# Splitting the HGRN2 diagonal and level score matmuls into 64-key column halves on TensorE

A Trainium2 kernel in raw Bass, reviewed for correctness before it was run.

## The reference

~~~python
import jax, jax.numpy as jnp
from jax import lax
import numpy as np
D_MODEL = 1024
BATCH = 1
SEQ = 512
DEPTH = 1
CHUNK = 64
EPS = 1e-6
GMLP_BLOCK = 128
GMLP_GROUPS = 4
GMLP_GROUP_DIM = 128
GMLP_WIDTH = GMLP_GROUPS * GMLP_GROUP_DIM
HG_HEADS = 8
HG_DK = 128
HG_DV = D_MODEL // HG_HEADS
HG_WIDTH = HG_HEADS * HG_DK
HG_VWIDTH = HG_HEADS * HG_DV
N_BRANCH = 2
D_FF = 4 * D_MODEL
IN_SPLITS = (GMLP_WIDTH, GMLP_WIDTH, HG_WIDTH, HG_WIDTH, HG_VWIDTH, HG_VWIDTH, D_MODEL, D_MODEL)
IN_COLS = sum(IN_SPLITS)
def rmsnorm(x, g):
    xf = x.astype(jnp.float32)
    y = xf * lax.rsqrt(jnp.mean(xf * xf, axis=-1, keepdims=True) + EPS)
    return (y * g.astype(jnp.float32)).astype(x.dtype)
def layernorm(x, g, b):
    xf = x.astype(jnp.float32)
    mu = jnp.mean(xf, axis=-1, keepdims=True)
    xc = xf - mu
    y = xc * lax.rsqrt(jnp.mean(xc * xc, axis=-1, keepdims=True) + EPS)
    return (y * g.astype(jnp.float32) + b.astype(jnp.float32)).astype(x.dtype)
def chunk_causal_mask(n):
    c = jnp.arange(n) // CHUNK
    return c[None, :] <= c[:, None]
def gmlp_branch(zu, zv, ln_g, ln_b, w_s, b_s):
    B, S, _ = zu.shape
    nb = S // GMLP_BLOCK
    u = jax.nn.gelu(zu, approximate=False)
    v = layernorm(jax.nn.gelu(zv, approximate=False), ln_g, ln_b)
    v = v.reshape(B, nb, GMLP_BLOCK, GMLP_GROUPS, GMLP_GROUP_DIM)
    w = jnp.where(chunk_causal_mask(GMLP_BLOCK)[None], w_s, 0).astype(v.dtype)
    mixed = jnp.einsum('gqp,bnpgc->bnqgc', w, v) + b_s.T.astype(v.dtype)[None, None, :, :, None]
    return u * mixed.reshape(B, S, GMLP_WIDTH)
def hgrn2_lower_bounds(lb_param):
    p = jax.nn.softmax(lb_param.astype(jnp.float32), axis=0)
    return jnp.cumsum(p, axis=0) - p[0]
def hgrn2_chunkwise(q, k, v, log_f):
    B, S, H, DK = q.shape
    DV = v.shape[-1]
    nc = S // CHUNK
    def to_chunks(t):
        return t.reshape(B, nc, CHUNK, H, t.shape[-1]).transpose(1, 0, 3, 2, 4)
    tri = jnp.tril(jnp.ones((CHUNK, CHUNK), dtype=bool))[:, :, None]
    def step(state, inp):
        qb, kb, vb, gb = inp
        cum = jnp.cumsum(gb, axis=2)
        o_inter = jnp.einsum('bhtk,bhkv->bhtv', qb * jnp.exp(cum), state)
        rel = cum[:, :, :, None, :] - cum[:, :, None, :, :]
        decay = jnp.exp(jnp.where(tri, rel, -jnp.inf))
        scores = jnp.einsum('bhtk,bhsk,bhtsk->bhts', qb, kb, decay)
        o_intra = jnp.einsum('bhts,bhsv->bhtv', scores, vb)
        last = cum[:, :, -1:, :]
        k_dec = kb * jnp.exp(last - cum)
        state = state * jnp.exp(last[:, :, 0, :])[..., None] + jnp.einsum('bhsk,bhsv->bhkv', k_dec, vb)
        return state, o_inter + o_intra
    state0 = jnp.zeros((B, H, DK, DV), jnp.float32)
    _, out = lax.scan(step, state0, (to_chunks(q), to_chunks(k), to_chunks(v), to_chunks(log_f)))
    return out.transpose(1, 0, 3, 2, 4).reshape(B, S, H, DV)
def hgrn2_branch(zq, zf, zi, zo, lb, layer_idx, norm_g):
    B, S, _ = zq.shape
    dt = zq.dtype
    zf32 = zf.astype(jnp.float32)
    if layer_idx == 0:
        log_f = jax.nn.log_sigmoid(zf32)
        k = jax.nn.sigmoid(-zf32)
    else:
        f = lb[None, None, :] + (1.0 - lb[None, None, :]) * jax.nn.sigmoid(zf32)
        log_f = jnp.log(f)
        k = 1.0 - f
    q = jax.nn.silu(zq.astype(jnp.float32))
    heads = lambda t, d: t.reshape(B, S, HG_HEADS, d)
    o = hgrn2_chunkwise(heads(q, HG_DK), heads(k, HG_DK),
                        heads(zi.astype(jnp.float32), HG_DV), heads(log_f, HG_DK))
    o = rmsnorm(o, norm_g) * jax.nn.silu(heads(zo.astype(jnp.float32), HG_DV))
    return o.reshape(B, S, HG_VWIDTH).astype(dt)
def first_inputs(seed: int = 0) -> dict:
    key = jax.random.key(seed)
    ks = jax.random.split(key, 16)
    n = jax.random.normal
    f32 = jnp.float32
    return {
        "x": n(ks[0], (BATCH, SEQ, D_MODEL), f32),
        "w_in": n(ks[1], (DEPTH, D_MODEL, IN_COLS), f32) * D_MODEL ** -0.5,
        "gmlp_ln_g": 1.0 + 0.05 * n(ks[2], (DEPTH, GMLP_WIDTH), f32),
        "gmlp_ln_b": 0.02 * n(ks[3], (DEPTH, GMLP_WIDTH), f32),
        "gmlp_ws": n(ks[4], (DEPTH, GMLP_GROUPS, GMLP_BLOCK, GMLP_BLOCK), f32) * GMLP_BLOCK ** -0.5,
        "gmlp_bs": 1.0 + 0.05 * n(ks[5], (DEPTH, GMLP_GROUPS, GMLP_BLOCK), f32),
        "w_up_a": n(ks[6], (DEPTH, GMLP_WIDTH, D_MODEL), f32) * GMLP_WIDTH ** -0.5,
        "hg_lb": 0.5 * n(ks[7], (DEPTH, HG_WIDTH), f32),
        "hg_norm_g": 1.0 + 0.05 * n(ks[8], (DEPTH, HG_DV), f32),
        "w_up_b": n(ks[9], (DEPTH, HG_VWIDTH, D_MODEL), f32) * HG_VWIDTH ** -0.5,
        "w_out": n(ks[10], (DEPTH, D_MODEL, D_MODEL), f32) * D_MODEL ** -0.5,
        "norm_mix": 1.0 + 0.05 * n(ks[11], (DEPTH, D_MODEL), f32),
        "norm_ffn": 1.0 + 0.05 * n(ks[12], (DEPTH, D_MODEL), f32),
        "w_ff1": n(ks[13], (DEPTH, D_MODEL, D_FF), f32) * D_MODEL ** -0.5,
        "w_ff2": n(ks[14], (DEPTH, D_FF, D_MODEL), f32) * (0.5 * D_FF ** -0.5),
        "final_norm": 1.0 + 0.05 * n(ks[15], (D_MODEL,), f32),
    }
def first_block(x, w_in, gmlp_ln_g, gmlp_ln_b, gmlp_ws, gmlp_bs, w_up_a, hg_lb, hg_norm_g,
              w_up_b, w_out, norm_mix, norm_ffn, w_ff1, w_ff2, final_norm):
    split_points = [int(s) for s in np.cumsum(IN_SPLITS)[:-1]]
    lower_bounds = hgrn2_lower_bounds(hg_lb)
    for l in range(DEPTH):
        h = rmsnorm(x, norm_mix[l])
        proj = h @ w_in[l]
        zu, zv, zq, zf, zi, zo, g_a, g_b = jnp.split(proj, split_points, axis=-1)
        y_a = gmlp_branch(zu, zv, gmlp_ln_g[l], gmlp_ln_b[l], gmlp_ws[l], gmlp_bs[l]) @ w_up_a[l]
        y_b = hgrn2_branch(zq, zf, zi, zo, lower_bounds[l], l, hg_norm_g[l]) @ w_up_b[l]
        mix = jax.nn.sigmoid(g_a) * y_a + jax.nn.sigmoid(g_b) * y_b
        x = x + mix @ w_out[l]
        h = rmsnorm(x, norm_ffn[l])
        x = x + jnp.square(jax.nn.relu(h @ w_ff1[l])) @ w_ff2[l]
    return rmsnorm(x, final_norm)
DEPTH_2 = 2
N_A = DEPTH_2 // 2
N_B = DEPTH_2 - N_A
N_HEADS = 16
HEAD_DIM = D_MODEL // N_HEADS
CONV_W = 3
D_FF_2 = 2816
Q_BLOCK = 128
def rmsnorm_2(x, g):
    xf = x.astype(jnp.float32)
    y = xf * lax.rsqrt(jnp.mean(xf * xf, axis=-1, keepdims=True) + EPS)
    return (y * g).astype(x.dtype)
def causal_dwconv(u, w):
    width = w.shape[0]
    s = u.shape[1]
    up = jnp.pad(u, ((0, 0), (width - 1, 0), (0, 0)))
    return sum(up[:, i:i + s] * w[i] for i in range(width))
def short_conv_mixer(xn, w_in, conv_w, w_out):
    proj = xn @ w_in
    b, c, h = jnp.split(proj, 3, axis=-1)
    u = causal_dwconv(c * h, conv_w)
    return (b * u) @ w_out
def conv_ffn(xn, w_up, conv_w, w_down):
    up = xn @ w_up
    a, g = jnp.split(up, 2, axis=-1)
    a = causal_dwconv(a, conv_w)
    return (jax.nn.silu(a) * g) @ w_down
def forgetting_attention(q, k, v, c):
    bsz, nh, s_len, hd = q.shape
    nb = s_len // Q_BLOCK
    scale = hd ** -0.5
    qb = q.reshape(bsz, nh, nb, Q_BLOCK, hd).transpose(2, 0, 1, 3, 4)
    cb = c.reshape(bsz, nh, nb, Q_BLOCK).transpose(2, 0, 1, 3)
    kpos = jnp.arange(s_len)
    def one_block(args):
        q_i, c_i, i = args
        s = jnp.einsum('bhqd,bhkd->bhqk', q_i, k, preferred_element_type=jnp.float32) * scale
        s = s + c_i[..., None] - c[:, :, None, :]
        qpos = i * Q_BLOCK + jnp.arange(Q_BLOCK)
        s = jnp.where(kpos[None, :] <= qpos[:, None], s, -jnp.inf)
        p = jax.nn.softmax(s, axis=-1)
        return jnp.einsum('bhqk,bhkd->bhqd', p.astype(v.dtype), v)
    o = lax.map(one_block, (qb, cb, jnp.arange(nb)))
    return o.transpose(1, 0, 3, 2, 4).reshape(bsz, s_len, nh * hd)
def second_inputs(seed: int = 0) -> dict:
    key = jax.random.key(seed)
    ks = jax.random.split(key, 17)
    f32 = jnp.float32
    out_scale = (2 * DEPTH_2) ** -0.5
    def nrm(k, shape, scale):
        return jax.random.normal(k, shape, f32) * scale
    def gain(k, shape):
        return 1.0 + 0.02 * jax.random.normal(k, shape, f32)
    x = nrm(ks[0], (BATCH, SEQ, D_MODEL), 1.0)
    attn_norm = gain(ks[1], (DEPTH_2, D_MODEL))
    ffn_norm = gain(ks[2], (DEPTH_2, D_MODEL))
    a_w_in = nrm(ks[3], (N_A, D_MODEL, 3 * D_MODEL), D_MODEL ** -0.5)
    a_conv = nrm(ks[4], (N_A, CONV_W, D_MODEL), CONV_W ** -0.5)
    a_w_out = nrm(ks[5], (N_A, D_MODEL, D_MODEL), out_scale * D_MODEL ** -0.5)
    kv_norm = gain(ks[6], (D_MODEL,))
    w_kvf = jnp.concatenate([
        nrm(ks[7], (D_MODEL, 2 * D_MODEL), D_MODEL ** -0.5),
        nrm(ks[8], (D_MODEL, N_HEADS), 0.1 * D_MODEL ** -0.5),
    ], axis=1)
    b_f = jax.random.uniform(ks[9], (N_HEADS,), f32, 1.0, 6.0)
    k_norm = gain(ks[10], (HEAD_DIM,))
    b_w_qg = nrm(ks[11], (N_B, D_MODEL, 2 * D_MODEL), D_MODEL ** -0.5)
    q_norm = gain(ks[12], (N_B, HEAD_DIM))
    b_w_out = nrm(ks[13], (N_B, D_MODEL, D_MODEL), out_scale * D_MODEL ** -0.5)
    ffn_w_up = nrm(ks[14], (DEPTH_2, D_MODEL, 2 * D_FF_2), D_MODEL ** -0.5)
    ffn_conv = nrm(ks[15], (DEPTH_2, CONV_W, D_FF_2), CONV_W ** -0.5)
    ffn_w_down = nrm(ks[16], (DEPTH_2, D_FF_2, D_MODEL), out_scale * D_FF_2 ** -0.5)
    return {"x": x, "attn_norm": attn_norm, "ffn_norm": ffn_norm,
            "a_w_in": a_w_in, "a_conv": a_conv, "a_w_out": a_w_out,
            "kv_norm": kv_norm, "w_kvf": w_kvf, "b_f": b_f, "k_norm": k_norm,
            "b_w_qg": b_w_qg, "q_norm": q_norm, "b_w_out": b_w_out,
            "ffn_w_up": ffn_w_up, "ffn_conv": ffn_conv, "ffn_w_down": ffn_w_down}
def second_block(x, attn_norm, ffn_norm, a_w_in, a_conv, a_w_out, kv_norm, w_kvf, b_f,
              k_norm, b_w_qg, q_norm, b_w_out, ffn_w_up, ffn_conv, ffn_w_down):
    bsz, s_len, d = x.shape
    k = v = c = None
    for l in range(DEPTH_2):
        if l < N_A:
            xn = rmsnorm_2(x, attn_norm[l])
            x = x + short_conv_mixer(xn, a_w_in[l], a_conv[l], a_w_out[l])
        else:
            if l == N_A:
                h = rmsnorm_2(x, kv_norm)
                kvf = h @ w_kvf
                k_s = kvf[..., :d].reshape(bsz, s_len, N_HEADS, HEAD_DIM)
                v_s = kvf[..., d:2 * d].reshape(bsz, s_len, N_HEADS, HEAD_DIM)
                f_logit = (kvf[..., 2 * d:] + b_f).astype(jnp.float32)
                k = rmsnorm_2(k_s, k_norm).transpose(0, 2, 1, 3)
                v = v_s.transpose(0, 2, 1, 3)
                c = jnp.cumsum(jax.nn.log_sigmoid(f_logit), axis=1).transpose(0, 2, 1)
            j = l - N_A
            xn = rmsnorm_2(x, attn_norm[l])
            qg = xn @ b_w_qg[j]
            q = rmsnorm_2(qg[..., :d].reshape(bsz, s_len, N_HEADS, HEAD_DIM), q_norm[j])
            q = q.transpose(0, 2, 1, 3)
            o = forgetting_attention(q, k, v, c)
            o = o * jax.nn.sigmoid(qg[..., d:])
            x = x + o @ b_w_out[j]
        xn = rmsnorm_2(x, ffn_norm[l])
        x = x + conv_ffn(xn, ffn_w_up[l], ffn_conv[l], ffn_w_down[l])
    return x
def setup_inputs(seed=0):
    out = dict(first_inputs(seed))
    for name, value in second_inputs(seed + 1).items():
        if name != "x":
            out[name + "_2"] = value
    return out
def reference(
    x, w_in, gmlp_ln_g, gmlp_ln_b, gmlp_ws, gmlp_bs, w_up_a, hg_lb, hg_norm_g, w_up_b, w_out,
    norm_mix, norm_ffn, w_ff1, w_ff2, final_norm, attn_norm_2, ffn_norm_2, a_w_in_2, a_conv_2,
    a_w_out_2, kv_norm_2, w_kvf_2, b_f_2, k_norm_2, b_w_qg_2, q_norm_2, b_w_out_2, ffn_w_up_2,
    ffn_conv_2, ffn_w_down_2,
):
    x = first_block(
        x, w_in, gmlp_ln_g, gmlp_ln_b, gmlp_ws, gmlp_bs, w_up_a, hg_lb, hg_norm_g, w_up_b,
        w_out, norm_mix, norm_ffn, w_ff1, w_ff2, final_norm,
    )
    return second_block(
        x, attn_norm_2, ffn_norm_2, a_w_in_2, a_conv_2, a_w_out_2, kv_norm_2, w_kvf_2, b_f_2,
        k_norm_2, b_w_qg_2, q_norm_2, b_w_out_2, ffn_w_up_2, ffn_conv_2, ffn_w_down_2,
    )
_drawn_inputs = setup_inputs
def setup_inputs(seed=0):
    import zlib
    import numpy as np
    out = dict(_drawn_inputs(seed))
    spreads = {}
    factors = {'gmlp_ln_g': 3.265,
     'gmlp_ln_b': 8.0,
     'gmlp_bs': 2.757,
     'hg_norm_g': 2.942,
     'attn_norm_2': 3.383,
     'ffn_norm_2': 5.384,
     'kv_norm_2': 28.985,
     'k_norm_2': 31.997,
     'q_norm_2': 27.439}
    for name, (base, spread) in spreads.items():
        noise = np.random.default_rng([zlib.crc32(name.encode()), seed]).standard_normal(out[name].shape)
        drawn = base * np.exp(spread * noise) if base else spread * noise
        out[name] = __import__('jax').numpy.asarray(drawn.astype(out[name].dtype))
    for name, factor in factors.items():
        out[name] = (out[name] * factor).astype(out[name].dtype)
    return out
~~~

## The kernel before

This version passed the check below.

Parts that the change does not touch are left out, as marked.

~~~python
from contextlib import ExitStack, contextmanager
import numpy as np
import concourse.bass as bass
from concourse import mybir
P = 128
SEQ = 512
D = 1024
DT = D // P
GROUPS = 4
HEADS_H = 8
D_FF1 = 4 * D
FF1_CHUNKS = D_FF1 // D
D_FF2 = 2816
FF2_TILES = D_FF2 // P
FF2_CHUNKS = (8, 8, 6)
HEADS_A = 16
HEAD_DIM = 64
EPS = 1e-6
BLK = SEQ // P
HALVES = (64, 32, 16, 8, 4, 2, 1)
LEVELS = len(HALVES)
NEG = -1e30
EXP_AND_LOG = 6
ARENA = 17328
RING = 3
FEED = 2
FILL = {0: [("zu", i) for i in range(4)], 8: [("gb", 6), ("gb", 7), ("upa", 0), ("upa", 1), ("upa", 2)]}
# ... lines 28 to 31 left out
ORDER = [("zv", i) for i in range(4)]
# ... lines 33 to 40 left out
AT = {key: i for i, key in enumerate(ORDER)}
START = {name: i for (name, n), i in AT.items() if n == 0}
N_PANELS = len(ORDER)
LEVEL_GROUPS = ((0, 1), (2, 3), (4, 5), (6,))
GROUPS_L = len(LEVEL_GROUPS)
CONST_COLS, LATE_COLS, PARAM_COLS = {}, {}, {}
# ... lines 47 to 51 left out
N_CONST = _at
LATE = _at = CONST_COLS["reset"][0]
# ... lines 54 to 56 left out
N_LATE = _at - LATE
# ... lines 58 to 64 left out
N_PARAM = _at
# ... lines 66 to 78 left out
def build(nc, xT, panels, const, late, param, rows, ws, outT):
    F, R, BF = mybir.dt.float32, mybir.dt.float32r, mybir.dt.bfloat16
    ALU, AX = mybir.AluOpType, mybir.AxisListType
    ACT = mybir.ActivationFunctionType
    ctx = ExitStack()
    with ctx:
        def sb(name, shape, dt=F):
            return ctx.enter_context(nc.sbuf_tensor(name, shape, dt))
        def sem(name):
            return ctx.enter_context(nc.semaphore(name))
# ... lines 89 to 96 left out
        A, B = (a_hi, a_lo), (b_hi, b_lo)
# ... lines 98 to 131 left out
        used[0] = after_ln
        qk = take(2 + LEVELS, SEQ)
        first_sq = qk[:, 0:DT, :]
        z, za, g, cum, cum_r = take(SEQ), take(SEQ), take(SEQ), take(SEQ), take(SEQ)
        q, k, vT, silu_o = take(SEQ), take(SEQ), take(SEQ), take(2, SEQ)
# ... lines 137 to 158 left out
        OFF_P = [0, 128, 384, 768]
        OFF_T = [0, 5 * P, 8 * P, 4 * P]
# ... lines 161 to 168 left out
        ps = ctx.enter_context(nc.psum_tensor("ps", [P, 8, SEQ], F))
# ... lines 170 to 221 left out
        S = START
        SCORES = {(0, 3): (2, 0), (0, 2): (3, 0), (0, 0): (3, 384), (0, 1): (4, 0),
                  (1, 3): (5, 0), (1, 2): (6, 0), (1, 0): (6, 384), (1, 1): (7, 0)}
        SCORE_ORDER = [(side, b) for b in (3, 2, 0, 1) for side in (0, 1)]
        SOFTMAX_ORDER = [(side, b) for side in (0, 1) for b in (3, 2, 0, 1)]
        SCORES_BEFORE = (1, 5, 5, 7, 7, 7, 7, 8)
        MAXIMA_BEFORE = (1, 3, 3, 4, 5, 7, 7, 8)
        TURNED = [(2, [(0, 0, 0)]), (3, [(0, 3, 0), (0, 1, P)]), (5, [(1, 0, 0)]), (6, [(1, 3, 0), (1, 1, P)]),
                  (7, [(0, 2, 0), (1, 2, 2 * P)])]
        def half_of(side):
            return slice(side * HEAD_DIM, (side + 1) * HEAD_DIM)
        @block.sync
        def _(sp):
# ... lines 235 to 273 left out
        def _(act):
# ... lines 275 to 301 left out
            def square_x(s, m):
                if s > 0 or m >= 2:
                    act.wait_ge(summed, 8 * s + m - 1)
                nc.scalar.activation(squares[:, m % 2, :], x[:, m, :], ACT.Square).then_inc(squared, 1)
            def split_x(m, name, to):
                split(to[0][:, m, :], x[:, m, :], gain(name, m)).then_inc(x_high, 1)
            load_exp_and_log()
            act.wait_ge(param_in, 16)
# ... lines 310 to 337 left out
            def head(h, a):
# ... lines 339 to 373 left out
                if h is not None:
                    act.wait_ge(q_arg, h + 1)
                    nc.scalar.activation(za[:, :], za[:, :], ACT.Exp).then_inc(q_sig, 1)
                    act.wait_ge(spans_done, h * 3 + 1)
                    nc.scalar.activation(qk[:, 0, :], qk[:, 0, :], ACT.Exp).then_inc(decays_done, 1)
                high(p + 5)
                if h in (3, 4):
                    split_gmlp((0, 1) if h == 3 else (2, 3))
                if h is not None:
                    act.wait_ge(spans_done, h * 3 + 2)
                    nc.scalar.activation(qk[:, 2:6, :], qk[:, 2:6, :], ACT.Exp).then_inc(decays_done, 1)
                if a is not None:
                    act.wait_ge(o_made, a + 1)
                    nc.scalar.activation(o_sq[:, :], ps[:, 7, :], ACT.Square).then_inc(o_squared, 1)
                if h is not None:
                    act.wait_ge(spans_done, h * 3 + 3)
                    nc.scalar.activation(qk[:, 6:, :], qk[:, 6:, :], ACT.Exp).then_inc(decays_done, 1)
                    nc.scalar.activation(qk[:, 1, :], cum[:, :], ACT.Exp)
                    nc.scalar.activation(chunk_decay[:, :], cum[:, P - 1:SEQ:P], ACT.Exp).then_inc(decays_done, 1)
                fill = FILL[h] if h is not None else FILL[HEADS_H][4:]
# ... lines 394 to 416 left out
            for m in range(DT):
# ... lines 418 to 420 left out
                split(a_hi[:, m, :], y[:, m, :]).then_inc(hid_high, 1)
            def residual(p0, s, name, to):
                for m in range(DT):
                    high(p0 + m + FEED)
                    act.wait_ge(evicted, p0 + m + 1)
                    square_x(s, m)
                    split_x(m, name, to)
            residual(S["out1"], S_FFN, "norm_ffn", B)
            def ff1_up(ch):
# ... lines 430 to 493 left out
            def root_k(m):
                if m > 0:
                    act.wait_ge(k_normed, m)
                root(R_K + m, ps[:, 7, :], 1.0 / HEAD_DIM, k_inv[:, :])
            act.wait_ge(late_in, 16)
            split(halves_r, c("halves")).then_inc(halves_made, 1)
# ... lines 500 to 526 left out
            def softmax(a):
                for (side, b), before in zip(SOFTMAX_ORDER, MAXIMA_BEFORE):
                    bk, at = SCORES[side, b]
                    act.wait_ge(maxed, a * 2 * BLK + before)
                    nc.scalar.activation(prob[side][:, OFF_P[b]:OFF_P[b] + P * (b + 1)], ps[:, bk, at:at + P * (b + 1)],
                                         ACT.Exp, bias=row_neg[:, side * BLK + b:side * BLK + b + 1],
                                         accum_out=row_sum[:, side * BLK + b:side * BLK + b + 1]).then_inc(exped, 1)
            def copy_prob(a):
# ... lines 535 to 538 left out
                nc.scalar.copy(prob_t[:, :, OFF_T[2]:], ps[:, 7, :].rearrange("p (s n) -> p s n", s=2)).then_inc(copied_even, 1)
            def pair(m, a):
                p = S["qg"] + 2 * m if m is not None else None
                if a is not None:
                    softmax(a)
                if m is not None:
# ... lines 545 to 549 left out
                    high(p + FEED + 1)
                    root(R_Q + m, ps[:, 4, :], 1.0 / HEAD_DIM, q_inv[:, :])
                if a is not None:
                    copy_prob(a)
# ... lines 554 to 563 left out
            for m in range(DT):
                pair(m, m - 1 if m > 0 else None)
            high(S["out3"] + FEED)
            pair(None, DT - 1)
            for m in range(DT):
                if m > 0:
# ... lines 570 to 575 left out
        def _(dve):
# ... lines 577 to 590 left out
            def sum_squares(s, m):
# ... lines 592 to 601 left out
                else:
                    dve.wait_ge(summed, 8 * s + m)
                    v.tensor_tensor(sum_sq[:, :], sum_sq[:, :], squares[:, m % 2, :], ALU.add).then_inc(summed, 1)
            def low_x(n, m, name, to):
                dve.wait_ge(x_high, 8 * n + m + 1)
                v.scalar_tensor_tensor(to[1][:, m, :], x[:, m, :], gain(name, m), to[0][:, m, :].bitcast(F),
                                       ALU.mult, ALU.subtract).then_inc(x_low, 1)
            def low_hid(count, m, src, to):
                dve.wait_ge(hid_high, count)
                v.tensor_tensor(to[1][:, m, :], src, to[0][:, m, :].bitcast(F),
                                ALU.subtract).then_inc(hid_low, 1)
            def residual(p0, s, n, name, to):
                for m in range(DT):
                    wait_made(p0 + m)
# ... lines 616 to 618 left out
                    if s is not None:
                        sum_squares(s, m)
                    low_x(n, m, name, to)
            v.memset(scores[:, :, :], 0.0).then_inc(scores_clear, 1)
            dve.wait_ge(param_in, 16)
# ... lines 624 to 636 left out
            def gmlp_bias():
                dve.wait_ge(ws_summed, 1)
                for gr in range(GROUPS):
                    at = slice(gr * P, (gr + 1) * P)
                    steps.done(v.scalar_tensor_tensor(mix_bias[:, at], ps[:, 7, at], gain("ln_b", gr), rows_sb[:, at],
                                                      ALU.mult, ALU.add))
                steps.wait()
# ... lines 644 to 662 left out
            def take_levels(gr, a):
# ... lines 664 to 666 left out
                masks = c("levels").bitcast(mybir.dt.uint8)
                for at, n in enumerate(LEVEL_GROUPS[gr]):
                    half = HALVES[n]
                    got = ps[:, 4 + gr % 2, at * 2 * P:(at + 1) * 2 * P]
                    if n == 0:
                        by_chunk = got.rearrange("p (j c n) -> p j c n", j=BLK // 2, c=2)
                        to = scores[:, :, half:P].rearrange("p (j c) n -> p j c n", c=2)
                        v.tensor_copy(to[0:half, :, 0, :], by_chunk[0:half, :, 0, :])
                        ins = v.tensor_copy(to[half:P, :, 1, :], by_chunk[half:P, :, 1, :])
                    else:
                        dst = scores[:, :, :].rearrange("p b (s t h) -> p b s t h", t=2, h=half)[:, :, :, 1, :]
# ... lines 678 to 698 left out
            def key_order(buf, first, across, half, column=1):
                steps = [[across, 2], [2 * half, SEQ // (4 * half)], [column, half]]
                return bass.AP(buf.tensor, buf.offset + first, [buf.ap[0]] + steps)
            def turn_back():
                for i, part in enumerate((even, odd_back)):
# ... lines 704 to 706 left out
            def span(n):
                if n == 0:
                    last = bass.AP(cum_r.tensor, cum_r.offset + P - 1, [cum_r.ap[0], [P + 1, 2], [P, 2], [0, P]])
                    return v.tensor_tensor(qk[:, 0, :].rearrange("p (c j n) -> p c j n", c=2, j=2), last,
                                           cum_k.rearrange("p (c j n) -> p c j n", c=2, j=2), ALU.subtract)
                half = HALVES[n - 1]
                lv = qk[:, 1 + n, :]
                cu = cum[:, :].rearrange("p (b s h) -> p b s h", s=2, h=half)
                v.tensor_tensor(key_order(lv, 0, half, half), key_order(cum_r, half - 1, SEQ // 2 + 1, half, 0),
# ... lines 716 to 719 left out
            def decay_queries(tiles):
                for n in tiles:
                    half = HALVES[n - 1]
                    lv = qk[:, 1 + n, SEQ // 2:SEQ].rearrange("p (s h) -> p s h", h=half)
                    qv = q[:, :].rearrange("p (b s h) -> p b s h", s=2, h=half)[:, :, 1, :]
                    v.tensor_tensor(lv, lv, qv, ALU.mult).then_inc(queries_decayed, 1)
# ... lines 726 to 733 left out
            def head(h, a):
# ... lines 735 to 819 left out
                if h is not None:
                    dve.wait_ge(decays_done, h * 4 + 4)
                    v.tensor_tensor(qk[:, 1, :], qk[:, 1, :], q[:, :], ALU.mult).then_inc(queries_decayed, 1)
                else:
                    fill_out(p + 3)
# ... lines 825 to 966 left out
            v.scalar_tensor_tensor(logit_a, logit, -1.0, logit, ALU.mult, ALU.max).then_inc(l_abs, 1)
            v.tensor_scalar(q_gain[:, :], gain("q_norm"), HEAD_DIM ** -0.5, None, ALU.mult)
            dve.wait_ge(late_in, 16)
            v.tensor_copy(gm_lo[:, :, :].rearrange("p g (h n) -> p (g h) n", n=P),
# ... lines 971 to 975 left out
            def forget_rows():
                dve.wait_ge(forget_high, 1)
                dve.wait_ge(log_done, 1)
                for r in (slice(32, 64), slice(96, 128)):
                    ins = v.tensor_tensor(forget[r, :], log_c[r, :], forget[r, :].bitcast(F), ALU.subtract)
                ins.then_inc(forget_done, 1)
            def maxima(a):
                for (side, b), before in zip(SOFTMAX_ORDER, SCORES_BEFORE):
                    bk, at = SCORES[side, b]
                    dve.wait_ge(scored, a * 2 * BLK + before)
                    v.tensor_reduce(row_neg[:, side * BLK + b:side * BLK + b + 1], ps[:, bk, at:at + P * (b + 1)],
                                    AX.X, ALU.max, negate=True).then_inc(maxed, 1)
            def scale_prob(a, side):
                dve.wait_ge(exped, a * 2 * BLK + (side + 1) * BLK)
                of = slice(side * BLK, (side + 1) * BLK)
                link(v.reciprocal(row_inv[:, of], row_sum[:, of]))
                for b in range(BLK):
                    at = prob[side][:, OFF_P[b]:OFF_P[b] + P * (b + 1)]
                    v.tensor_scalar(at, at, row_inv[:, side * BLK + b:side * BLK + b + 1], None,
                                    ALU.mult).then_inc(scaled, 1)
            def copy_prob(a):
                for side in range(2):
                    dve.wait_ge(turned_p, a * len(TURNED) + 2 * side + 2)
                    v.tensor_copy(prob_t[:, side, SEQ:2 * SEQ], ps[:, 6 if side else 3, :]).then_inc(copied_odd, 1)
            def pair(m, a):
                p = S["qg"] + 2 * m if m is not None else None
                if a is not None:
# ... lines 1003 to 1012 left out
                if a is not None:
                    copy_prob(a)
                if m is not None:
                    wait_root(R_Q + m)
                    v.scalar_tensor_tensor(q_n[:, :], q_raw[:, :], q_gain[:, :], q_inv[:, :],
                                           ALU.mult, ALU.mult).then_inc(q_normed, 1)
                    if m == 0:
                        forget_rows()
                    scale_out(gate[:, m % 2, :], p + 1).then_inc(evicted, 1)
                if a is not None:
                    dve.wait_ge(gate_done, a + 1)
                    dve.wait_ge(attended, a + 1)
                    v.tensor_tensor(o_all[:, :], ps[:, 4, :], gate[:, a % 2, :], ALU.mult).then_inc(attn_read, 1)
                if m is not None:
                    dve.wait_ge(gate_log, m + 1)
                    v.scalar_tensor_tensor(gate_l[:, :], gate[:, m % 2, :], 0.0, gate_l[:, :], ALU.min,
                                           ALU.subtract).then_inc(gate_arg, 1)
                if m is None:
                    low_hid(a + (HID_ATTN + 1), a, o_all[:, :], B)
            for m in range(DT):
                pair(m, m - 1 if m > 0 else None)
            pair(None, DT - 1)
            residual(S["out3"], S_FFN1, X_FFN1, "ffn_1", A)
            ffn(1)
        @block.tensor
        def _(pe):
            def product(p, hi, lo, tiles=DT, ready=None, done=None, part=None):
                j = p % RING
                part = part or (0, tiles)
                if part[0] == 0:
                    pe.wait_ge(w_low, p + 1)
                    if p >= GROUPS:
                        pe.wait_ge(evicted, p - 1)
                for kt in range(*part):
                    if ready is not None:
                        pe.wait_ge(ready, done + (kt + 1))
                    wh, wl = w_hi[:, j, kt * P:(kt + 1) * P], w_lo[:, j, kt * P:(kt + 1) * P]
                    o = ps[:, bank_of(p), :]
                    nc.tensor.matmul(o, wh, hi[:, kt, :], start=(kt == 0), stop=False)
                    nc.tensor.matmul(o, wh, lo[:, kt, :], start=False, stop=False)
                    ins = nc.tensor.matmul(o, wl, hi[:, kt, :], start=False, stop=(kt == tiles - 1))
                if part[1] == tiles:
                    ins.then_inc(made, 1)
            def sums(bank_n, weights, src):
                nc.tensor.matmul(ps[:, bank_n, :], weights, src, start=True, stop=True).then_inc(sums_ready, 1)
            def stream_sums(s):
                if s == S_MIX:
                    pe.wait_ge(c_in, 16)
                pe.wait_ge(summed, 8 * s + 8)
                sums(7, c("ones"), sum_sq[:, :])
            def linear(p0, n, hi, lo, ready, done, tiles=DT, stream=None):
                for m in range(n):
                    product(p0 + m, hi, lo, tiles, ready if m == 0 else None, done)
                    if m == 0 and stream is not None:
                        stream_sums(stream)
            def first_pair():
                def part(p, kt, w, src, start=False, stop=False):
                    return nc.tensor.matmul(ps[:, p, :], w[:, p, kt * P:(kt + 1) * P], src[:, kt, :],
                                            start=start, stop=stop)
                for kt in range(DT + 2):
                    if kt < DT:
                        pe.wait_ge(x_high, kt + 1)
                        for p in range(2):
                            pe.wait_ge(w_high, p + 1)
                            part(p, kt, w_hi, a_hi, start=(kt == 0))
                    if kt >= 2:
                        pe.wait_ge(x_low, kt - 1)
                        for p in range(2):
                            part(p, kt - 2, w_hi, a_lo)
                for p in range(2):
                    pe.wait_ge(w_low, p + 1)
                    for kt in range(DT):
                        ins = part(p, kt, w_lo, a_hi, stop=(kt == DT - 1))
                    ins.then_inc(made, 1)
            pe.wait_ge(scores_clear, 1)
            for n in range(5):
                nc.tensor.matmul(ps[:, 7, :], scores[:, 0, :], scores[:, :, :], start=True, stop=True)
            first_pair()
            product(2, a_hi, a_lo)
            stream_sums(S_MIX)
            product(3, a_hi, a_lo)
            def turn_zv(b):
                pe.wait_ge(gelu_done, GROUPS)
                for gr in range(GROUPS):
                    ins = nc.tensor.transpose(ps[:, 2 + b, gr * P:(gr + 1) * P],
                                              zv[:, gr, b * P:(b + 1) * P], c("ident"))
                ins.then_inc(v_turned, 1)
            def mix():
                pe.wait_ge(v_normed, BLK)
                for gr in range(GROUPS):
                    for b in range(BLK):
                        ins = nc.tensor.matmul(ps[:, 2 + gr, b * P:(b + 1) * P], vn[:, b, gr * P:(gr + 1) * P],
                                               ws_sb[:, gr, :], start=True, stop=True)
                    ins.then_inc(mixed, 1)
            def turns(a):
                pe.wait_ge(evicted, AT["heads", 4 * a + 2] + 1)
                if a > 0:
                    pe.wait_ge(sums_read, a + (R_HEAD))
                else:
                    pe.wait_ge(mixed_read, GROUPS)
                for b in range(BLK):
                    ins = nc.tensor.transpose(ps[:, 2, b * P:(b + 1) * P], vT[:, b * P:(b + 1) * P], c("ident"))
                ins.then_inc(turned_v, 1)
                pe.wait_ge(decays_done, a * 4 + 1)
                if a > 0:
                    pe.wait_ge(states_done, a)
                for b in range(BLK - 1):
                    ins = nc.tensor.transpose(ps[:, 3, b * P:(b + 1) * P],
                                              qk[:, 0, (b % 2 * 2 + b // 2) * P:(b % 2 * 2 + b // 2 + 1) * P], c("ident"))
                ins.then_inc(turned_k, 1)
                pe.wait_ge(q_done, a + 1)
                pe.wait_ge(k_done, a + 1)
                if a > 0:
                    pe.wait_ge(level_taken, a * GROUPS_L)
                for b in range(BLK):
                    at = slice(b * P, (b + 1) * P)
                    ins = nc.tensor.matmul(ps[:, 6, at], k[:, at], q[:, at], start=True, stop=True)
                ins.then_inc(diag_made, 1)
            def levels(gr, a):
                if gr == 0:
                    pe.wait_ge(decays_done, a * 4 + 3)
                    pe.wait_ge(queries_decayed, a * (LEVELS + 1) + LEVELS)
                if gr >= 2 or a > 0:
                    pe.wait_ge(level_taken, a * GROUPS_L + (gr - 1))
                for at, n in enumerate(LEVEL_GROUPS[gr]):
                    for j in range(BLK // 2):
                        pair = slice(j * P, (j + 1) * P)
                        to = at * 2 * P + j * P
                        ins = nc.tensor.matmul(ps[:, 4 + gr % 2, to:to + P], qk[:, 2 + n, 0:SEQ // 2][:, pair],
                                               qk[:, 2 + n, SEQ // 2:SEQ][:, pair], start=True, stop=True)
                ins.then_inc(level_made, 1)
            def chunk_kv(a):
                pe.wait_ge(copied_v, a + 1)
                pe.wait_ge(copied_k, a + 1)
                for b in range(BLK - 1):
                    ins = nc.tensor.matmul(ps[:, 3, b * P:(b + 1) * P], k_nat[:, b, :], v_nat[:, b, :],
                                           start=True, stop=True)
                ins.then_inc(kv_made, 1)
            def outputs(a):
                if a > 0:
                    pe.wait_ge(y_b, a)
                pe.wait_ge(states_done, a + 1)
                pe.wait_ge(queries_decayed, a * (LEVELS + 1) + (LEVELS + 1))
                pe.wait_ge(level_taken, a * GROUPS_L + GROUPS_L)
                for b in range(BLK):
                    at = slice(b * P, (b + 1) * P)
                    ins = nc.tensor.matmul(ps[:, 7, at], v_nat[:, b, :], scores[:, b, :], start=True, stop=(b == 0))
                    if b > 0:
                        ins = nc.tensor.matmul(ps[:, 7, at], state[:, b - 1, :], qk[:, 1, at], start=False, stop=True)
                ins.then_inc(o_made, 1)
            def output_sums(a):
                pe.wait_ge(o_squared, a + 1)
                sums(2, c("ones"), o_sq[:, :])
            def up_a(m):
                product(S["upa"] + m, gm_hi, gm_lo, GROUPS, gm_low if m == 0 else None, 0)
            def head(h, a):
                p = AT["heads", 4 * h]
                product(p, a_hi, a_lo)
                if h == 0:
                    for b in range(BLK):
                        turn_zv(b)
                    pe.wait_ge(ws_masked, 1)
                    nc.tensor.matmul(ps[:, 7, :], c("ones"), ws_sb[:, :, :], start=True, stop=True).then_inc(ws_summed, 1)
                if a is not None:
                    turns(a)
                    levels(0, a)
                product(p + 1, a_hi, a_lo, part=(0, 4))
                if a is not None:
                    levels(1, a)
                product(p + 1, a_hi, a_lo, part=(4, DT))
                if a is not None:
                    chunk_kv(a)
                    levels(2, a)
                product(p + 2, a_hi, a_lo, part=(0, 4))
                if a is not None:
                    levels(3, a)
                product(p + 2, a_hi, a_lo, part=(4, DT))
                product(p + 3, a_hi, a_lo, part=(0, 4))
                if a is not None:
                    outputs(a)
                product(p + 3, a_hi, a_lo, part=(4, DT))
                product(p + 4, a_hi, a_lo)
                if a is not None:
                    output_sums(a)
                for e in range(1, len(FILL[h])):
                    product(p + 4 + e, a_hi, a_lo)
                    if h == 0 and e == 1:
                        mix()
            def last_head(a):
                p = AT["gb", 6]
                product(p, a_hi, a_lo)
                turns(a)
                levels(0, a)
                product(p + 1, a_hi, a_lo, part=(0, 4))
                levels(1, a)
                product(p + 1, a_hi, a_lo, part=(4, DT))
                chunk_kv(a)
                levels(2, a)
                up_a(0)
                levels(3, a)
                up_a(1)
                outputs(a)
                up_a(2)
                output_sums(a)
                for m in range(3, DT):
                    up_a(m)
            for h in range(HEADS_H):
                head(h, h - 1 if h > 0 else None)
            last_head(HEADS_H - 1)
            linear(S["upb"], DT, b_hi, b_lo, hid_low, HID_HEADS)
            linear(S["out1"], DT, a_hi, a_lo, hid_low, HID_MIX)
            for ch in range(FF1_CHUNKS):
                p0 = S["ff1"] + 16 * ch
                linear(p0, DT, b_hi, b_lo, x_low if ch == 0 else None, 8 * X_FFN, stream=S_FFN if ch == 0 else None)
                linear(p0 + 8, DT, a_hi, a_lo, hid_low, 8 * ch + HID_FF1)
            for m in range(DT):
                product(S["conv_b"] + m, b_hi, b_lo, DT, x_low if m == 0 else None, 8 * X_ATTN0)
                if m == 0:
                    pe.wait_ge(final_sum, 2 * DT)
                    sums(7, c("ones"), sum_sq[:, :])
                    sums(6, c("ones"), sum_sq_2[:, :])
            linear(S["conv_ch"], 2 * DT, b_hi, b_lo, None, None)
            linear(S["out2"], DT, a_hi, a_lo, hid_low, HID_CONV)
            def ffn(l):
                p0, t0 = S[f"ffn_{l}"], 0
                norm, hid = (A, B) if l else (B, A)
                for n, size in enumerate(FF2_CHUNKS):
                    linear(p0, 2 * size, *norm, x_low if n == 0 else None, 8 * (X_FFN1 if l else X_FFN0),
                           stream=(S_FFN1 if l else S_FFN0) if n == 0 else None)
                    p0 += 2 * size
                    linear(p0, DT, *hid, hid_low, (HID_FFN1 if l else HID_FFN0) + t0, tiles=size)
                    p0 += DT
                    t0 += size
            ffn(0)
            pe.wait_ge(late_in, 16)
            def square_sums(bank_n, n):
                pe.wait_ge(halves_made, 1)
                pe.wait_ge(sq_low, n + 1)
                nc.tensor.matmul(ps[:, bank_n, :], halves_r, sq_hi, start=True, stop=False)
                nc.tensor.matmul(ps[:, bank_n, :], halves_r, sq_lo, start=False, stop=True).then_inc(sums_ready, 1)
            def k_sums(m):
                pe.wait_ge(sums_read, R_K + m)
                square_sums(7, m)
            def spread_v(m):
                pe.wait_ge(evicted, S["v"] + m + 1)
                if m >= 2:
                    pe.wait_ge(v_copied, m - 1)
                for b in range(BLK):
                    ins = nc.tensor.transpose(ps[:, 2 + m % 2, b * P:(b + 1) * P],
                                              v_raw[:, m % 2, b * P:(b + 1) * P], c("ident"))
                ins.then_inc(v_spread, 1)
# ... lines 1264 to 1280 left out
            def score_heads(a):
                pe.wait_ge(q_normed, a + 1)
                for b in (3, 2, 0, 1):
                    if a > 0 and b == 1:
                        pe.wait_ge(attn_read, a)
                    for side in range(2):
                        bk, at = SCORES[side, b]
                        nc.tensor.matmul(ps[:, bk, at:at + P * (b + 1)], q_n[half_of(side), b * P:(b + 1) * P],
                                         k_all[half_of(side), a, 0:P * (b + 1)], start=True, stop=False)
                    for side in range(2):
                        bk, at = SCORES[side, b]
                        hot = (2 * a + side) * P
                        nc.tensor.matmul(ps[:, bk, at:at + P * (b + 1)],
                                         gm_lo[half_of(side), hot // SEQ, hot % SEQ:hot % SEQ + P],
                                         forget[half_of(side), 0:P * (b + 1)], start=False, stop=False)
                    for n in range(2):
                        part = slice((1 - n) * HEAD_DIM, (1 - n) * HEAD_DIM + P)
                        for side in range(2):
                            bk, at = SCORES[side, b]
                            ins = nc.tensor.matmul(ps[:, bk, at + b * P:at + (b + 1) * P], mask_q[half_of(side), part],
                                                   mask_k[half_of(side), part], start=False, stop=(n == 1))
                            if n == 1:
                                ins.then_inc(scored, 1)
            def turn_prob(a, side):
                pe.wait_ge(scaled, a * 2 * BLK + (side + 1) * BLK)
                for bk, parts in TURNED[2:] if side else TURNED[:2]:
                    for side, b, at in parts:
                        for qb in range(b, BLK):
                            off, to = OFF_P[qb] + b * P, at + (qb - b) * P
                            ins = nc.tensor.transpose(ps[:, bk, to:to + P], prob[side][:, off:off + P], c("ident"))
                    ins.then_inc(turned_p, 1)
            def attend(a):
                pe.wait_ge(copied_even, a * 3 + 3)
                pe.wait_ge(copied_odd, a * 2 + 2)
                for b in range(BLK):
                    for side in range(2):
                        f = b * P + side * HEAD_DIM
                        ins = nc.tensor.matmul(ps[half_of(side), 4, b * P:SEQ], v_all[:, a, f:f + HEAD_DIM],
                                               prob_t[:, side, OFF_T[b]:OFF_T[b] + SEQ - P * b],
                                               start=(b == 0), stop=(b == BLK - 1))
                ins.then_inc(attended, 1)
            def pair(m, a):
                p = S["qg"] + 2 * m if m is not None else None
                if a is not None:
# ... lines 1325 to 1342 left out
                if a is not None:
                    if m is not None:
                        pe.wait_ge(sums_read, m + (R_Q + 1))
                    attend(a)
            pair(0, None)
            pe.wait_ge(forget_done, 1)
            for m in range(1, DT):
                pair(m, m - 1)
            pair(None, DT - 1)
            product(S["out3"], b_hi, b_lo, DT, hid_low, HID_ATTN, part=(7, DT))
            product(S["out3"] + 1, b_hi, b_lo, part=(7, DT))
            linear(S["out3"] + 2, DT - 2, b_hi, b_lo, None, None)
            ffn(1)
def constants():
    t = np.arange(P)
    levels = np.zeros((P, LEVELS, 2, P // 2), np.uint8)
    for n, half in enumerate(HALVES):
        later = t[t % (2 * half) >= half]
        same = t[:, None] // (2 * half) == later[None, :] // (2 * half)
        levels[:, n, 0] = same & (t[:, None] % (2 * half) < half)
        levels[:, n, 1] = levels[::-1, n, 0]
    diagonal = np.stack([np.eye(P), np.eye(P)[::-1]], axis=1).astype(np.uint8)
    reset = np.tile((np.arange(SEQ) % P != 0).astype(np.float32), (P, 1))
    def packed(a):
        return np.ascontiguousarray(a.reshape(P, -1)).view(np.float32)
    def bf16(a):
        return packed((np.ascontiguousarray(a, np.float32).view(np.uint32) >> 16).astype(np.uint16))
    band = np.arange(3 * HEAD_DIM)[None, :] - HEAD_DIM - t[:, None] % HEAD_DIM
    parts = {"ident": np.eye(P), "ones": np.ones((P, P)), "eps": np.full((P, 1), EPS), "reset": reset,
             "levels": packed(levels), "diagonal": packed(diagonal)}
    late = {"halves": (t[:, None] // HEAD_DIM == t[None, :] // HEAD_DIM),
            "mask_q": bf16(band == 0), "mask_k": bf16(np.where(band > 0, NEG, 0.0)),
            "onehot": -np.tile(np.eye(P // 4)[:, :HEADS_A], (4, 1))}
    return [np.concatenate([np.asarray(of[n], np.float32) for n in names], axis=1)
            for of, names in ((parts, CONST_COLS), (late, LATE_COLS))]
def by_panel(w):
    rows, cols = w.shape
    out = np.zeros((cols // P, P, DT, P), w.dtype)
    out[:, :, :rows // P] = w.reshape(rows // P, P, cols // P, P).transpose(2, 1, 0, 3)
    return out.reshape(cols // P, P, D)
def lay_out(i):
    w_in = i["w_in"][0]
# ... lines 1385 to 1415 left out
    panels = np.stack([stacks[name][n] for name, n in ORDER])
    def cols(a):
        return a.reshape(-1, P).T
    parts = {"norm_mix": cols(i["norm_mix"][0]), "norm_ffn": cols(i["norm_ffn"][0]),
             "final_norm": cols(i["final_norm"]), "attn_0": cols(i["attn_norm_2"][0]),
             "attn_1": cols(i["attn_norm_2"][1]), "ffn_0": cols(i["ffn_norm_2"][0]),
             "ffn_1": cols(i["ffn_norm_2"][1]), "kv": cols(i["kv_norm_2"]),
             "hg_norm": i["hg_norm_g"][0][:, None], "k_norm": np.tile(i["k_norm_2"], 2)[:, None],
             "q_norm": np.tile(i["q_norm_2"][0], 2)[:, None], "b_f": b_f,
             "ln_g": cols(i["gmlp_ln_g"][0]), "ln_b": cols(i["gmlp_ln_b"][0]),
             "a_conv": cols(i["a_conv_2"][0].reshape(-1)), "conv_0": cols(i["ffn_conv_2"][0].reshape(-1)),
             "conv_1": cols(i["ffn_conv_2"][1].reshape(-1))}
    param = np.concatenate([parts[n] for n in PARAM_COLS], axis=1)
    rows = i["gmlp_bs"][0].reshape(-1)
# ... lines 1430 to 1433 left out
def kernel(**inputs):
# ... lines 1435 to 1438 left out
    for name, a in lay_out({n: np.asarray(a) for n, a in inputs.items()}).items():
        a = np.ascontiguousarray(a)
        arrays[f"in_{name}"] = a
        args.append(nc.dram_tensor(f"in_{name}", a.shape, mybir.dt.from_np(a.dtype), kind="ExternalInput").ap())
    out = nc.dram_tensor("outT", (DT, P, SEQ), mybir.dt.float32, kind="ExternalOutput").ap()
# ... lines 1444 to 1447 left out
~~~

## The change

In each 128×128 diagonal or level score product, only some quadrants are ever taken by VectorE. The change issues each product as two 64-key matmuls that write PSUM partitions 0–63 and 64–127, and streams only the query columns each key half needs. `later_of` picks those columns: one contiguous half for level 0, two 32-column quarters for the finer levels. The two halves sit in different column tiles of the array, so about half the streaming is saved, while semaphores and readers stay as they were.

~~~diff
--- before.py
+++ after.py
@@ -1124,23 +1124,33 @@
                 pe.wait_ge(k_done, a + 1)
                 if a > 0:
                     pe.wait_ge(level_taken, a * GROUPS_L)
                 for b in range(BLK):
-                    at = slice(b * P, (b + 1) * P)
-                    ins = nc.tensor.matmul(ps[:, 6, at], k[:, at], q[:, at], start=True, stop=True)
+                    for s in range(2):
+                        keys = slice(b * P + s * HEAD_DIM, b * P + (s + 1) * HEAD_DIM)
+                        to = b * P + (s if b % 2 == 0 else 1 - s) * HEAD_DIM
+                        at = slice(to, to + HEAD_DIM)
+                        ins = nc.tensor.matmul(ps[half_of(s), 6, at], k[:, keys], q[:, at], start=True, stop=True)
                 ins.then_inc(diag_made, 1)
+            def later_of(cols, n, s):
+                if n == 0:
+                    return cols[:, s * HEAD_DIM:(s + 1) * HEAD_DIM]
+                quarters = cols.rearrange("p (c n) -> p c n", c=4)
+                return quarters[:, 1:3, :] if s else quarters[:, 0:4:3, :]
             def levels(gr, a):
                 if gr == 0:
                     pe.wait_ge(decays_done, a * 4 + 3)
                     pe.wait_ge(queries_decayed, a * (LEVELS + 1) + LEVELS)
                 if gr >= 2 or a > 0:
                     pe.wait_ge(level_taken, a * GROUPS_L + (gr - 1))
                 for at, n in enumerate(LEVEL_GROUPS[gr]):
                     for j in range(BLK // 2):
-                        pair = slice(j * P, (j + 1) * P)
                         to = at * 2 * P + j * P
-                        ins = nc.tensor.matmul(ps[:, 4 + gr % 2, to:to + P], qk[:, 2 + n, 0:SEQ // 2][:, pair],
-                                               qk[:, 2 + n, SEQ // 2:SEQ][:, pair], start=True, stop=True)
+                        for s in range(2):
+                            keys = qk[:, 2 + n, j * P + s * HEAD_DIM:j * P + (s + 1) * HEAD_DIM]
+                            later = later_of(qk[:, 2 + n, SEQ // 2 + j * P:SEQ // 2 + (j + 1) * P], n, s)
+                            ins = nc.tensor.matmul(later_of(ps[half_of(s), 4 + gr % 2, to:to + P], n, s), keys, later,
+                                                   start=True, stop=True)
                 ins.then_inc(level_made, 1)
             def chunk_kv(a):
                 pe.wait_ge(copied_v, a + 1)
                 pe.wait_ge(copied_k, a + 1)
~~~

## The check

The check is the build for the chip, then a run in the instruction-level simulator with its race detector on. The run must end, and the outputs must be finite and agree with the reference within bounds. The ways it can end:

A. it passes
B. a data race: two accesses to the same memory (SBUF, PSUM or DRAM) that nothing orders, a PSUM bank conflict among them
C. a semaphore race: a wait that different increments can meet, or an increment or clear that is not ordered with a wait and can change what the wait sees
D. deadlock or hang: instructions wait on each other for ever, whether the build finds the cycle, the simulator stops, or the run times out
E. NaN or inf turns up in an output or on the way
F. wrong values: finite, but they differ from the reference by more than the check allows
G. a read of memory that was never written or still holds another tile's data, or an access out of bounds
H. the build refuses the kernel: no space, an operand or instruction that the hardware rules do not allow, or a check of the builder such as low-precision accumulation
I. the chip stops the program with an error

## The review, before the run

**What changes in value.** Each new matmul is an exact sub-block of the old one. Key column `j * P + s * HEAD_DIM + i` lands on partition `s*64+i`, as before. In `levels`, `later_of` is applied identically to the output and the moving operand. In the diagonal, `at` indexes both `ps[half_of(s), 6, at]` and `q[:, at]`. Every written element keeps its old value, so the question is whether the readers use an element that is no longer written.

**Level 0.** `take_levels` copies `by_chunk[0:half, :, 0, :]` and `by_chunk[half:P, :, 1, :]`, with half = 64. The writes are s=0 to columns 0–63 and s=1 to columns 64–127 of each j. These match exactly.

**Levels 1–6.** The mask is `same & (t[:, None] % (2 * half) < half)`, reversed over partitions for odd blocks.
- With 2·half ≤ 64, an even block pairs keys 0–63 with later queries 0–31 (quarter 0), and keys 64–127 with quarter 1.
- For an odd block, reversed partitions 0–63 are natural keys 64–127, hence quarter 3. Partitions 64–127 need quarter 2.
- `quarters[:, 0:4:3, :]` gives 0 and 3; `quarters[:, 1:3, :]` gives 1 and 2. The mask is fully covered.

**Diagonal.** The mask is `np.eye(P)` for even blocks and `np.eye(P)[::-1]` for odd. Odd blocks need partitions 0–63 against columns 64–127, and `(s if b % 2 == 0 else 1 - s)` does that.

**Unwritten PSUM (least trust).** The masked readers probably still cover the full tiles.
- Banks 4 and 5 were filled completely by `mix()` (`ps[:, 2 + gr, ...]`, gr = 2, 3) before the first `levels`, so leftovers there are finite.
- Bank 6 is different. No visible matmul before the first `turns` writes it: warm-up and sums use 7, `turn_zv` and `mix` use 2–5, and the first pair uses 0 and 1. `bank_of` is hidden. Half of each partition's columns in bank 6 probably stays NaN through all eight heads.
- The diagonal reader is hidden. Its mask is packed as uint8, like the level masks. The levels write interleaved columns of `scores` that must not disturb other levels, which implies a predicated copy. A predicated copy drops the NaN; a multiply by the mask would give NaN·0 = NaN.
- The remaining risk is a multiplying reader, or a simulator that rejects NaN on an operand even when unselected.

**Ordering.** `diag_made` and `level_made` still ride on the last matmul, and matmuls complete in program order (the Trainium skill, "TensorE: Matmul & The Clock Gate"). Increments per head are unchanged: one `diag_made` and four `level_made`. Bank reuse is still held by `level_taken`: `a * GROUPS_L` before bank 6, and `a * GROUPS_L + (gr - 1)` before banks 4 and 5. No new engine pair shares a bank, and no wait is added, so there is no new cycle.

**Accumulation bits.** Every changed matmul has `start=True, stop=True`. A start clears bits, not data, in its bank and quadrants (the Trainium skill, "PSUM — Partial Sum Buffer"). The old code also restarted within one bank. Split products hold open groups only in their own banks.

**Legality.**
- A 128-row, 64-column weight writing `ps[half_of(side), 4, ...]` already exists in `attend`.
- The visible uses of `k`, `q` and `qk` suggest plain fp32: VectorE reads `q` and `qk` without a bitcast.
- A stepped slice whose length is not a multiple of the step already exists in `cum[:, P - 1:SEQ:P]`.
- Output and moving shapes agree: [64, 2, 32] against [128, 2, 32], or 64 columns each.
- Key columns reach at most 255, and later columns at most 511.
- `half_of` is defined before the engine blocks.

**Numerics.** The contraction is still 128 deep with the same operands, so no precision change is expected.

Chances: A 0.66, B 0.02, C 0.01, D 0.01, E 0.15, F 0.04, G 0.07, H 0.03, I 0.01.

Forecast: A

## The result

The version read memory that it had not written, or went out of bounds.

~~~text
RuntimeError: Attempt to read data for psum tensor ps (id: 1) accessed memory that's partially uninitialized
~~~

## The repair

A later version passed the same check. Against the failing version:

~~~diff
--- before.py
+++ after.py
@@ -1080,19 +1080,19 @@
                         for p in range(2):
                             part(p, kt - 2, w_hi, a_lo)
                 for p in range(2):
                     pe.wait_ge(w_low, p + 1)
                     for kt in range(DT):
                         ins = part(p, kt, w_lo, a_hi, stop=(kt == DT - 1))
                     ins.then_inc(made, 1)
             pe.wait_ge(scores_clear, 1)
             for n in range(5):
-                nc.tensor.matmul(ps[:, 7, :], scores[:, 0, :], scores[:, :, :], start=True, stop=True)
+                nc.tensor.matmul(ps[:, 6 if n == 0 else 7, :], scores[:, 0, :], scores[:, :, :], start=True, stop=True)
             first_pair()
             product(2, a_hi, a_lo)
             stream_sums(S_MIX)
             product(3, a_hi, a_lo)
             def turn_zv(b):
                 pe.wait_ge(gelu_done, GROUPS)
                 for gr in range(GROUPS):
                     ins = nc.tensor.transpose(ps[:, 2 + b, gr * P:(gr + 1) * P],
                                               zv[:, gr, b * P:(b + 1) * P], c("ident"))
~~~

## Why

**The fault.** Before the change, each diagonal matmul wrote `ps[:, 6, at]`: all 128 partitions by 128 columns. The four blocks therefore filled the whole of bank 6 for every head. The new loop writes `ps[half_of(s), 6, at]` with `at` only 64 columns wide.

For partitions 0–63 (s=0), the written columns are:
- b=0: 0–63
- b=1: 192–255
- b=2: 256–319
- b=3: 448–511

That is 256 of 512 columns. Partitions 64–127 get the complementary 256. So 32,768 of the bank's 65,536 elements are no longer written by the product.

Nothing visible before the first `turns` writes the other half. The warm-up loop writes bank 7. `first_pair` writes banks 0 and 1, `turn_zv` and `mix` write banks 2–5, and the early sums go to bank 7. `bank_of` is left out above.

The first `turns(a)` has a=0 and is reached from `head(1, 0)`. After it raises `diag_made`, VectorE reads bank 6 in lines left out above. If that read covers the full tiles, as it could while the matmul filled them, it takes in columns no instruction ever wrote. The simulator then reports "accessed memory that's partially uninitialized". "Partially" fits a region that is half written. The masks that pick the diagonal do not help, because the message concerns the read itself, before any element is dropped.

**Why the level banks do not fail the same way.** `levels` was narrowed too, and for the finer levels its outputs cover only two of the four quarters per half. Its banks are 4 and 5. `mix()` runs in `head(0, None)` and writes `ps[:, 2 + gr, b * P:(b + 1) * P]` over all four b, so gr=2 and gr=3 fill banks 4 and 5 completely. Leftover columns there are stale but written.

**Not the accumulation bits.** Each `start=True` matmul clears bits over its bank and quadrants. The old code also issued four such starts in bank 6 before the read, and it passed.

**The repair.** Only one line changes. The first of the five warm-up matmuls now targets bank 6: `ps[:, 6 if n == 0 else 7, :]`. Its operands are `scores[:, 0, :]` and `scores[:, :, :]`, which is 128 output partitions by 512 columns, so it fills the whole bank. VectorE has set `scores` to 0.0, and `pe.wait_ge(scores_clear, 1)` orders that before the matmul, so the bank holds zeros. The matmul precedes every diagonal product in TensorE's program order, so the diagonal values land on top of it. The other four warm-up matmuls still go to bank 7, and the number of matmuls is unchanged.

The narrowed matmuls, `later_of` and the diagonal column choice are untouched and pass. The check therefore finds no fault in the half-tile selection once bank 6 has been written in full.

**Cure or silence.** The repair makes the unselected elements defined and finite, which removes the cause of the message. If the reader drops those elements, the output never depended on them, and the repair changes no value.

**Not settled.** The message names only the tensor `ps`, with no bank or instruction. Bank 6 follows from the repair, which alone turns the failure into a pass. The reader's exact access pattern and operation are left out above.

## On a chip

Probably only the checker objects: nothing shown here describes such a read check on a chip, and by the Trainium skill's page "PSUM — Partial Sum Buffer" a kernel simply finds the data the previous kernel left, or 0.0 in a fresh process. If the diagonal reader is a predicated copy, that stale data is dropped. If it multiplied by the mask, a leftover NaN or inf could reach the scores; the code shown does not settle which, and neither was run on a chip.

## The review in hindsight

The review found the cause and chose another letter. It wrote that no visible matmul before the first `turns` writes bank 6, and that "Half of each partition's columns in bank 6 probably stays NaN through all eight heads".

The step that went wrong was the next one: "A predicated copy drops the NaN". That argues about the value that comes out of the reader. It leaves open whether the simulator accepts the read at all, which the review kept only as a "remaining risk".

A VectorE read of unwritten PSUM is a failure of its own under this check, whatever the instruction does with the elements. The review itself judged that the masked readers "probably still cover the full tiles". Put beside the write count, 256 of 512 columns per partition, that already points to a read of unwritten memory.

The weights were also inverted. E was given 0.15 and G 0.07, although a full-tile read of a half-written bank meets the read check before any NaN can travel.

The comparison with banks 4 and 5, filled by `mix()`, was correct. It isolated bank 6 as the one bank with narrowed writes and no visible earlier full write. The coverage analysis of levels and diagonal was also right, since the repaired version keeps that code and passes.

## What to carry to other kernels

When a change narrows what a producer writes, list the region every reader still reads, and find an earlier full write for each part no longer covered, bank by bank. A mask or predicate after the read does not excuse reading unwritten PSUM in the simulator. Where another phase has filled a bank through the same tensor, as with banks 4 and 5 of `ps` here, the leftover data is written but stale, so check that the reader drops it. Where none has, check that a full write of a known value is ordered before the first read; here a warm-up matmul already in the kernel provided it.
